# A change to a kernel

A Trainium2 kernel in raw Bass. Each change is traced through the code before it is run; then its result is given, and at the end why.

## The inputs

From the reference program:

~~~python
D_MODEL = 1024
BATCH = 1
SEQ = 512
DEPTH = 1
RWKV_HEADS = 8
RWKV_HEAD = 64
RWKV_WIDTH = RWKV_HEADS * RWKV_HEAD
DECAY_LORA = 64
AAA_LORA = 64
GATE_LORA = 128
RWKV_COLS = 3 * RWKV_WIDTH + DECAY_LORA + AAA_LORA + GATE_LORA
RWKV_SPLITS = [RWKV_WIDTH, 2 * RWKV_WIDTH, 3 * RWKV_WIDTH,
               3 * RWKV_WIDTH + DECAY_LORA, 3 * RWKV_WIDTH + DECAY_LORA + AAA_LORA]
DECAY_SCALE = 0.606531
LN_X_EPS = 64e-5
ATT_HEADS = 8
ATT_HEAD = 64
ATT_WIDTH = ATT_HEADS * ATT_HEAD
ATT_COLS = 3 * ATT_WIDTH
MOBA_BLOCK = 256
MOBA_TOPK = 3
Q_BLOCK = 128
ROPE_THETA = 10000.0
GATE_COLS = 2 * D_MODEL
IN_COLS = RWKV_COLS + ATT_COLS + GATE_COLS
N_GROUPS = 4
EXPERTS_PER_GROUP = 8
N_EXPERTS = N_GROUPS * EXPERTS_PER_GROUP
EXPERT_TOPK = 2
D_EXPERT = D_MODEL // 2
NORM_EPS = 1e-6
NEG_INF = -1e30
kernel_name = 'hybrid_rwkv7_moba_hmoe'
~~~

The reference program's inputs, by name, type and shape:

~~~text
x: float32 [1, 512, 1024]
c: float32 [1, 1024]
w_ada: float32 [1, 1024, 6144]
b_ada: float32 [1, 6144]
ln1_g: float32 [1, 1024]
ln2_g: float32 [1, 1024]
w_in: float32 [1, 1024, 5376]
mu_shift: float32 [1, 1792]
w0: float32 [1, 512]
w_lora_up: float32 [1, 64, 512]
a0: float32 [1, 512]
a_lora_up: float32 [1, 64, 512]
g_lora_up: float32 [1, 128, 512]
k_k: float32 [1, 512]
k_a: float32 [1, 512]
r_k: float32 [1, 8, 64]
lnx_g: float32 [1, 512]
lnx_b: float32 [1, 512]
q_norm_g: float32 [1, 64]
k_norm_g: float32 [1, 64]
w_br_rwkv: float32 [1, 512, 1024]
w_br_moba: float32 [1, 512, 1024]
w_out: float32 [1, 1024, 1024]
w_rg: float32 [1, 1024, 4]
b_rg: float32 [1, 4]
w_re: float32 [1, 1024, 32]
b_re: float32 [1, 32]
w1: float32 [1, 32, 1024, 512]
w3: float32 [1, 32, 1024, 512]
w2: float32 [1, 32, 512, 1024]
~~~

## The kernel

This version passes the check below. Parts that the changes do not touch are left out, as marked.

~~~python
import numpy as np
import concourse.bass as bass
from concourse import mybir
from contextlib import ExitStack
P = 128
SEQ, D = 512, 1024
TT = SEQ // P
KT = D // P
HD = 64
HEADS = 8
W = HEADS * HD
CT = W // P
# ... lines 13 to 24 left out
def shape_constants():
# ... lines 26 to 34 left out
    for n, m in enumerate([1, 2, 4, 8, 16, 32]):
# ... lines 36 to 42 left out
    half = HD // 2
# ... lines 44 to 46 left out
    tiles = lambda a: a.reshape(TT, P, HD).transpose(1, 0, 2).reshape(P, TT * HD)
# ... lines 48 to 56 left out
    parts["centre"] = eye - same / HD
    at, cols = {}, 0
    for k, v in parts.items():
        at[k] = (cols, v.shape[1])
# ... lines 61 to 63 left out
VECS = [("mu_shift", 14)] + [(n, CT) for n in ("w0", "a0", "k_k", "k_a", "r_k", "lnx_g", "lnx_b")] + [("b_ada", 2 * KT), ("ln1_g", KT), ("c", KT)]
VEC_AT = {n: (sum(k for _, k in VECS[:i]), k) for i, (n, k) in enumerate(VECS)}
VEC_COLS = sum(k for _, k in VECS)
def hybrid_layer(nc, A, out):
# ... lines 68 to 71 left out
    with ctx:
# ... lines 73 to 84 left out
        mid_r = sbr("mid_r", [P, 2 * CT * SEQ + TT * 3 * W], f32r)
        tokm_r = sbr("tokm_r", [P, TT, CT, 4, P], f32r)
# ... lines 87 to 92 left out
        bank = [banks[i // 2][:, i % 2, :] for i in range(8)]
# ... lines 94 to 102 left out
        ahat = sb("ahat", [P, CT, SEQ])
        bhat = sb("bhat", [P, CT, SEQ])
        qkv = sb("qkv", [P, TT, 3 * W])
        tokm = sb("tokm", [P, TT, CT, 4, P])
        cols = sb("cols", [P, VEC_COLS + 14 + 4 + 16])
        small = sb("small", [P, 64])
        eps_x, eps2 = small[:, 60:61], small[:, 58:59]
        vec = {n: cols[:, at:at + k] for n, (at, k) in VEC_AT.items()}
        mu, bias1, ln1, c_col = vec["mu_shift"], vec["b_ada"], vec["ln1_g"], vec["c"]
        mu1 = cols[:, VEC_COLS:VEC_COLS + 14]
        col = dict(vec, k_a1=cols[:, VEC_COLS + 14:VEC_COLS + 18])
        mod1 = cols[:, VEC_COLS + 18:VEC_COLS + 34]
        shift1, scale1 = mod1[:, 0:KT], mod1[:, KT:2 * KT]
        one = small[:, 59:60]
        squares = qkv[:, :, 0:D]
        rstd_rows = bhat[:, 0, :]
        turn_bank = (1, 0, 2, 3, 4, 5, 6, 7)
        ADA_ORDER = [0, 2, 1, 3]
        ada_turn = ADA_ORDER.index
        def ada_rows_of(n):
            t, i = ((2, 2), (2, 3), (3, 2), (3, 1))[ada_turn(n)]
            return tokm[:, t, i, :, :].rearrange("p a b -> p (a b)")
        row_heads = small[:, 56:57]
        warm = hT[:, 0, 0:P]
        xp = [ring[:, 2, i, :] for i in range(8)]
        xs = [mod[:, i, :] for i in range(8)]
        lora_wa = tokm[:, 3, 3, :, :].rearrange("p a b -> p (a b)")
        decay_end = sb("decay_end", [P, CT, NCH])
        decay_end2 = sb("decay_end2", [P, TT, HEADS])
        flat = ring[:, :, :, :].rearrange("p s k n -> p (s k n)")
        def group_part(k, at, n, heads=4):
            return flat[:, 3072 * k + at:3072 * k + at + n].rearrange("p (h n) -> p h n", h=heads)
        NG = 4
        FORMS = [flat[:, 3072 * k:3072 * k + 1024].rearrange("p (f h n) -> p f h n", f=4, h=4) for k in range(NG)]
        INV, INVT = ([group_part(k, at, 256) for k in range(NG)] for at in (1024, 1280))
        PP, XX, WU, HH = ([group_part(k, at, n) for k in range(NG)] for at, n in ((1536, 256), (1792, 256), (2048, 512), (2560, 256)))
        GG, QQ = PP, INV
        HH_OF = [flat[:, 6144 * i:6144 * i + 6144].rearrange("p (g n) -> p g n", g=2)[:, :, 2560:2816] for i in range(2)]
        STATE = xs[0].rearrange("p (h n) -> p h n", h=HEADS)
        DECAYS = mod[:, 1:5, :].rearrange("p a n -> p (a n)").rearrange("p (s h n) -> p s h n", s=TT, h=HEADS)
        gqk = zr[:, 12, 0:2 * HD].rearrange("p (a d) -> p a d", a=2)
        ssq = zr[:, 12, 128:192]
# ... lines 145 to 151 stand in the diff
        rsum = zr[:, 13, 0:2 * P].rearrange("p (b n) -> p b n", b=2)
        NUNIT = HEADS // 2 * TT
        tile_of = lambda u: TT - 1 - u % TT
        ln2_bc = zr[:, 8:10, :].rearrange("p a n -> p (a n)")
        merged = zr
        msc = [zr[:, 12 + i, :] for i in range(2)]
        ada_buf = sb("ada_buf", [P, NADA, 512])
        y_squares = ada_buf[:, 1:5, :]
        gn_rows, gn_inverse, lora_g = ada_buf[:, 0, :], ada_buf[:, 1, :], ada_buf[:, 5, :]
        gates = [ada_buf[:, i, :] for i in (2, 3, 4, 2)]
        first.close()
        NSLOT = 3
        w_ring = keep("w_ring", [P, 5, KT * DE])
        picked = keep("picked", [P, 2, D])
        xT = keep("xT", [P, KT, 2 * SLOTS])
        w_ab = keep("w_ab", [P, KT * DE])
        w_qkv = keep("w_qkv", [P, KT * DE])
        silu_a, hid = (keep(n, [SLOTS, DE]) for n in ("silu_a", "hid"))
        hidT = keep("hidT", [P, 4, SLOTS])
        slot_rows = keep("slot_rows", [SLOTS, NPASS], i32)
        row_weight = keep("row_weight", [SLOTS, NPASS])
        now = keep("now", [P, 2], i32)
        passes = keep("passes", [1, 1 + MAXOV], i32)
        pair_slots = keep("pair_slots", [P, NEXP // 2], i32)
        keep("w_pad", [P, 600 + NPASS - NEXP // 2])
        w_tok = keep("w_tok", [P, 2, KT * DE])
        W1_IN = [w_ab[:, :], w_tok[:, 1, :], w_ring[:, 4, :]]
        W3_IN = [w_tok[:, 0, :], w_ring[:, 1, :], w_qkv[:, :]]
        W2_IN = [w_ring[:, 2, :], w_ring[:, 3, :], w_ring[:, 0, :]]
        w13_view = lambda flat: flat.rearrange("p (k n) -> p k n", k=KT)
        w2_view = lambda flat: flat.rearrange("p (k n) -> p k n", k=4)
        h2 = W3_IN[2].rearrange("p (t n) -> p t n", t=TT)
        first_w1 = (ada_buf[:, :, :].rearrange("p k n -> p (k n)"), mod[:, 4:6, :].rearrange("p k n -> p (k n)"))
        ys = mod[0:SLOTS, 2:6, :].rearrange("p (b a) n -> p b (a n)", b=2)
        rt_at = CONST_AT["causal2"][0]
        rt = consts[:, rt_at:rt_at + 1920]
        rt2 = mod[:, 0:2, :].rearrange("p a n -> p (a n)")
        NR = GROUPS + NEXP
        xT_flat = xT[:, :, :].rearrange("p k n -> p (k n)")
        h2T_low = picked[:, :, :].rearrange("p b (a n) -> p (b a) n", n=SEQ)
        h2T_high = [ap.rearrange("p (k n) -> p k n", k=4) for ap in (
            xT_flat[:, 0:512], xT_flat[:, 512:1024], rt[:, 1024:1536], qkv.rearrange("p t n -> p (t n)")[:, 4096:4608])]
# ... lines 194 to 241 left out
        pt_mm, pt_a, pv_mm, pv_out = sem("pt_mm"), sem("pt_a"), sem("pv_mm"), sem("pv_out")
# ... lines 243 to 277 left out
        gn_mm, gn_v, gn_a = sem("gn_mm"), sem("gn_v"), sem("gn_a")
        w_ada = A["w_ada"].rearrange("b p (k n) -> b p k n", k=KT)
        R0, R1, R2, T0, ZR, QF, MF = 0, 1, 2, 3, 5, 6, 7
        flat_of = {R0: ring[:, 0, :, :].rearrange("p k n -> p (k n)"), R1: ring[:, 1, :, :].rearrange("p k n -> p (k n)"),
                   R2: ring[:, 2, :, :].rearrange("p k n -> p (k n)"), T0: tokm[:, 0:2, :, :, :].rearrange("p t c a b -> p (t c a b)"),
                   ZR: zr[:, 0:KT, :].rearrange("p k n -> p (k n)"), QF: qkv[:, :, :].rearrange("p t n -> p (t n)"), MF: mod[:, :, :].rearrange("p a n -> p (a n)")}
        part_of = {R0: ring_r[:, 0, :, :].rearrange("p k n -> p (k n)"), R1: ring_r[:, 1, :, :].rearrange("p k n -> p (k n)"),
                   T0: tokm_r[:, 0:2, :, :].rearrange("p t c q n -> p (t c q n)"),
                   QF: mid_r[:, 2 * CT * SEQ:], MF: mod_r[:, :, :].rearrange("p a n -> p (a n)")}
        FIRST = [("ada", 0, R1), ("ada", 2, T0), ("z", 0, R0), ("z", 1, QF), ("ada", 1, ZR), ("ada", 3, R2), ("z", 2, R1), ("z", 3, R0), ("z", 4, QF),
                 ("att", 0, R1), ("att", 1, R0), ("att", 2, MF), ("att", 3, R1), ("att", 4, R0), ("att", 5, MF)]
        FREE_FOR = {("z", 1): (first_act, TT), ("z", 2): (ada_mm, 1), ("z", 3): (z_mm, 2), ("z", 4): (z_mm, 5), ("att", 0): (z_mm, 8),
                    ("att", 1): (z_mm, 11), ("att", 3): (att_mm, 2), ("att", 4): (att_mm, 4), ("att", 5): (att_mm, 6)}
        BUF_OF = {(kind, n): v for kind, n, v in FIRST}
        NTH_OF = {(kind, n): sum(w == v for _, _, w in FIRST[:i]) + 1 for i, (kind, n, v) in enumerate(FIRST)}
        Z_N = [256] + [384] * 4
        MIX_AT = {("z", n): KT * sum(Z_N[:n]) for n in range(5)}
        MIX_AT.update({("att", n): KT * (sum(Z_N) + 256 * n) for n in range(6)})
        mix_n = lambda kind, n: Z_N[n] if kind == "z" else 256
        def land(eng, kind, n):
            eng.wait_ge(ring_in[BUF_OF[kind, n]], 16 * NTH_OF[kind, n])
        def first_view(kind, n):
            if kind == "ada":
                return flat_of[BUF_OF[kind, n]].rearrange("p (k n) -> p k n", k=KT)
            return flat_of[BUF_OF[kind, n]][:, 0:KT * mix_n(kind, n)].rearrange("p (k n) -> p k n", k=KT)
        def parts_view(kind, n):
            size, buf = KT * mix_n(kind, n), BUF_OF[kind, n]
            lo = part_of[buf][:, 0:size]
            hi = part_of[buf][:, 4096 - 2048:4096] if kind == "att" else part_of[MF][:, 0:size] if buf == R0 else part_of[T0][:, 0:size] if buf == R1 else part_of[QF][:, 3072:3072 + size]
            return tuple(f.rearrange("p (k n) -> p k n", k=KT) for f in (hi, lo))
        items = []
        blocks_of = lambda name, k: A[name].rearrange("b p (k n) -> b p k n", k=k)
        w_gate = blocks_of("w_gate", KT)
        N_BEFORE_MERGE = len(items)
        for b, name in enumerate(("w_br_rwkv", "w_br_moba")):
            items += [(blocks_of(name, CT)[0], mg_mm, KT * (b + 1))]
            items += [(w_gate[2 * b + j], mg_mm, KT * b + 4 * (j + 1)) for j in range(2)]
        items += [(blocks_of("w_out", KT)[j], out_mm, TT * (j + 1)) for j in range(2)]
        slot_of = [2, 4, 3, 0, 4, 1, 4, 0]
        nth_in_slot = [slot_of[:i].count(v) + 1 + sum(w == v for _, _, w in FIRST) for i, v in enumerate(slot_of)]
        last_in_slot = [max([j for j in range(i) if slot_of[j] == v], default=None) for i, v in enumerate(slot_of)]
        def slot_view(i, k=KT):
            return slot_flat(slot_of[i]).rearrange("p (k n) -> p k n", k=k)
        def slot_flat(v, ring=ring, tokm=tokm):
            return (ring[:, v, :, :].rearrange("p k n -> p (k n)") if v < NRING else
                    tokm[:, (0, 2)[v - NRING]:(2, 4)[v - NRING], :, :, :].rearrange("p t c a b -> p (t c a b)"))
        CUT = [(N_BEFORE_MERGE + i, slot, free) for i, slot, free in ((1, 0, 0), (2, 1, 0), (4, 2, KT), (5, 3, KT), (6, 2, KT + 4), (7, 1, 2 * KT))]
        QK_ORDER = (0, 4, 1, 5, 2, 6, 3, 7)
# ... lines 326 to 331 stand in the diff
        CUT_OF = {c[0]: n for n, c in enumerate(CUT)}
        CUT_AFTER = {0: 1, KT - 2: 2, KT + 1: 3, KT + 5: 4}
        Z_CUTS = 2 * 5 + KT + 2 * 6
        z_cut_count = lambda n: 2 * n + (0, 4, KT)[min(n, 2)]
        z_half_count = lambda n, half: ((0, 6), (5, 7))[n][half] if n < 2 else z_cut_count(n) + half
        h_cut_count = lambda k: k + (4 if k >= 4 else 1)
        att_cut_count = lambda n: z_cut_count(5) + 2 * n
        cut_count = lambda n: Z_CUTS + 2 * n + (KT if n == 5 else 0)
        def cut_views(i):
            return tuple(slot_flat(v, ring_r, tokm_r).rearrange("p (k n) -> p k n", k=KT) for v in (CUT[CUT_OF[i]][1], slot_of[i]))
        h_hi, h_lo = x_r[:, :, :], hT_r[:, :, :]
        m_hi, m_lo = hT_r[:, :, :], zr_r[:, 0:KT, :]
        qkv_r = mid_r[:, 2 * CT * SEQ:].rearrange("p (t n) -> p t n", t=TT)
        br_hi = qkv_r[:, :, 0:D]
        y_hi = (zr_r[:, 8:8 + CT, :], qkv_r[:, :, D:D + SEQ])
        y_lo = tuple(mid_r[:, CT * SEQ * b:CT * SEQ * (b + 1)].rearrange("p (k n) -> p k n", k=CT) for b in range(2))
        y_of = (ahat, bhat)
# ... lines 349 to 355 stand in the diff
        ADA_Q = (22, 38, 54, 64)
        block = ctx.enter_context(nc.Block())
        @block.sync
        def _(sp):
            for t in range(TT):
                sp.dma_start(x[:, t, :], A["x"][P * t:P * t + P, :]).then_inc(s_sum[t], 16)
            for kind, n, buf in FIRST:
                if (kind, n) in FREE_FOR:
                    sp.wait_ge(*FREE_FOR[kind, n])
                if kind == "ada":
                    src = w_ada[n]
                else:
                    src = A["w_mix"][:, MIX_AT[kind, n]:MIX_AT[kind, n] + KT * mix_n(kind, n)].rearrange("p (k n) -> p k n", k=KT)
                if (kind, n) == ("ada", 2):
                    sp.dma_start(first_view(kind, n)[:, 0:4, :], src[:, 0:4, :]).then_inc(ring_in[buf], 16)
                    sp.dma_start(first_view(kind, n)[:, 4:KT, :], src[:, 4:KT, :]).then_inc(s_ada2, 16)
                    continue
                sp.dma_start(first_view(kind, n), src).then_inc(ring_in[buf], 16)
                if (kind, n) == ("ada", 3):
                    sp.dma_start(lora_wa[0:64, :], A["w_lora_up"]).then_inc(s_lora_w, 16)
                    sp.dma_start(lora_wa[64:128, :], A["a_lora_up"]).then_inc(s_lora_w, 16)
            sp.wait_ge(att_mm, 12)
            sp.dma_start(lora_g, A["g_lora_up"]).then_inc(s_lora_w, 16)
            def ada_pieces(first, last):
                for q in range(first, last):
                    if q >= NADA:
                        sp.wait_ge(ada_used, q - NADA + 1)
                    n, k = 4 + q // KT, q % KT
                    sp.dma_start(ada_buf[:, q % NADA, :], w_ada[n, :, k, :]).then_inc(ada_ld[q % NADA], 16)
            for i, (src, _, _) in enumerate(items):
                before = last_in_slot[i]
                if before is not None:
                    sp.wait_ge(items[before][1], items[before][2])
                if i == N_BEFORE_MERGE:
                    sp.wait_ge(gn_mm, 1)
                if i == N_BEFORE_MERGE + 2:
                    sp.wait_ge(gn_done, CT)
                    sp.dma_start(w_route[:, :, 0:GROUPS], A["w_rg"].rearrange("(k p) n -> p k n", p=P)).then_inc(s_route_w, 16)
                    sp.dma_start(w_route[:, :, GROUPS:NR], A["w_re"].rearrange("(k p) n -> p k n", p=P)).then_inc(s_route_w, 16)
                    sp.dma_start(b_route[:, 0:GROUPS], A["b_rg"].partition_broadcast(P)).then_inc(s_route_w, 16)
                    sp.dma_start(b_route[:, GROUPS:NR], A["b_re"].partition_broadcast(P)).then_inc(s_route_w, 16)
                    sp.wait_ge(pv_out, NUNIT)
# ... lines 398 to 412 left out
            def load_half(dst, src, half, landed):
                part = slice(2048 * half, 2048 * half + 2048)
                sp.dma_start(dst[:, part], src[:, part]).then_inc(landed, 16)
            def load_w13_parts(e):
                c = e % NSLOT
                for q in range(4):
                    part = slice(1024 * q, 1024 * q + 1024)
# ... lines 420 to 441 left out
            for half, done in enumerate((TT + 3, 2 * TT + 1)):
# ... lines 443 to 457 left out
            for e in (LAST - 1, LAST):
                sp.wait_ge(w2_mm, e - NSLOT + 1)
                landed = w2_part[e - LAST + 1]
                for q in range(len(landed)):
                    part = slice(4096 // len(landed) * q, 4096 // len(landed) * (q + 1))
# ... lines 463 to 493 left out
        def _(act):
# ... lines 495 to 510 left out
            def cut_first(kind, n, half):
                if half == 0:
                    land(act, kind, n)
                ks = slice(4 * half, 4 * half + 4)
# ... lines 515 to 542 left out
            def att_copy(g):
                h, t = g // 2, 2 * (g % 2)
                act.wait_ge(att_mm, g + 1)
                act.activation(qkv[:, t:t + 2, 256 * h:256 * h + 256], bank[4 + g % 3][:, :].rearrange("p (t n) -> p t n", t=2), ACT.Copy).then_inc(att_out, 1)
# ... lines 547 to 639 left out
            for half in range(2):
# ... lines 641 to 654 left out
                            src, dst = a_[:, 256:512], INVT[k]
                        else:
                            src, dst = a_[:, :], group_part(k, 1024, 512, 8)
                        act.activation(dst.rearrange("p h n -> p (h n)"), src, ACT.Copy).then_inc(solve_a[k], 1)
                if half == 0:
                    act.activation(ident_bf, ident, ACT.Copy)
                    act.activation(mask_bf, const("diag_mask"), ACT.Copy)
                for n in range(4):
                    at = 4 * half + n
                    act.wait_ge(out_y, at + 1)
                    act.activation(y_squares[:, :, CH * at:CH * at + CH], bank[2 * n + 1][:, 0:256].rearrange("p (c t) -> p c t", c=CT), ACT.Square)
                    act.activation(ahat[:, :, CH * at:CH * at + CH], bank[2 * n + 1][:, 0:256].rearrange("p (c t) -> p c t", c=CT), ACT.Copy).then_inc(out_a, 1)
            def turned_qk(i):
                j = QK_ORDER[i]
                act.wait_ge(qk_mm, i + 1)
                act.activation((qT, kT)[j // 4][:, j % 4, :], bank[QK_BANK[i]][:, :], ACT.Copy, scale=(1.0 if j // 4 else -HD ** -0.5)).then_inc(qk_a, 1)
            def gate_out(ct):
                act.wait_ge(gn_mm, GN_MM[f"gate{ct}"])
                if ct == 3:
                    act.wait_ge(gn_done, 1)
                act.activation(gates[ct], bank[GATE_BANK[ct]][:, :], ACT.Copy).then_inc(gn_a, 1)
            for i in range(3):
                turned_qk(i)
            act.wait_ge(gn_mm, GN_MM["squares"])
            act.activation(gn_rows, bank[3][:, :], ACT.Sqrt, bias=eps_x, scale=1.0 / HD).then_inc(gn_a, 1)
            turned_qk(3)
            act.activation(small[:, 57:58], one, ACT.Exp)
            def exps(u):
                i, at = tile_of(u), 8 * (u % 4)
                if u >= 3:
                    act.wait_ge(pt_mm, u - 2)
                act.wait_ge(max_v, u + 1)
                for odd in range(2):
                    act.activation(PROB[u % 3][:, odd, 0:P * (i + 1)], banks[u % 2][:, odd, 0:P * (i + 1)], ACT.Exp, bias=stat[:, at + odd:at + odd + 1],
                                   scale=-1.0, accum_out=stat[:, at + 4 + odd:at + 5 + odd]).then_inc(exp_a, 1)
            def turned_probs(u):
                n = P * (tile_of(u) + 1)
                act.wait_ge(pt_mm, u + 1)
# ... lines 693 to 706 stand in the diff
            def cut_branch_weights(b, q):
                if q == 0:
                    ring_wait(act, br_item(b))
                cut_branch(br_hi[:, :, quarter(q)], slot_view(br_item(b), CT)[:, :, quarter(q)])
            exps(0)
            gate_out(0)
            gate_out(1)
            exps(1)
            for u in range(NUNIT):
                turned_probs(u)
                if u + 2 < NUNIT:
                    exps(u + 2)
                if u in GATE_AT:
                    gate_out(GATE_AT[u])
                if u in QK_AT:
# ... lines 722 to 728 stand in the diff
            for j in range(2 * KT):
                act.wait_ge(mg_mm, j + 1)
                if j >= 2:
                    act.wait_ge(mg_v, j - 1)
                act.activation(msc[j % 2], bank[2 + j % 2][:, :], ACT.Sigmoid).then_inc(mg_sig, 1)
                if j >= 4 and j % 2 == 0:
                    ada_copy(2 + j // 2)
                if j == 2:
                    act.wait_ge(pv_out, NUNIT)
                    for k in range(CT):
                        cut_branch(y_hi[1][:, k, :], bhat[:, k, :])
                if j == 5:
                    for q in range(2):
                        cut_branch_weights(1, q)
                if j == KT:
                    for q in range(2, 4):
                        cut_branch_weights(1, q)
                if j in CUT_AFTER:
                    cut_item(CUT_AFTER[j])
            ada_copy(10)
            ada_copy(11)
            for k in range(KT):
                act.wait_ge(mg_v, KT + k + 1)
                if k == 0:
                    act.wait_ge(mg_mm, 2 * KT)
                cut_hi(m_hi[:, k, :], merged[:, k, :])
            cut_item(5)
            def half_square(n, t):
                act.wait_ge(x2_done, TT * n + t + 1)
                if n or t:
                    act.wait_ge(ssq2, TT + 2 * t if n else t)
                act.activation(square_sc, x[:, t, 512 * n:512 * n + 512], ACT.Square,
                               accum_out=ln_stat[:, 4 * n + t:4 * n + t + 1]).then_inc(ssq2, 1)
            def turned_h2(t, n):
                act.wait_ge(h2t_mm, 2 * t + n + 1)
                if (t, n) == (2, 1):
                    act.wait_ge(ssq2, 3 * TT)
                act.activation(h2T_high[t] if n else h2T_low[:, :, P * t:P * t + P], h2t_bank(t, n)[:, :].rearrange("p (k n) -> p k n", k=4), ACT.Copy).then_inc(h2t_a, 1)
# ... lines 767 to 824 left out
        def _(pool):
# ... lines 826 to 831 left out
            pool.wait_ge(prep_done, CT)
            pool.wait_ge(lora_mm, 2 * CT)
# ... lines 834 to 836 left out
            heads = lambda ap: ap.rearrange("p (h d) -> p h d", d=HD)
            for i in range(2 * TT):
                t, q = i // 2, heads(qkv[:, i // 2, W * (i % 2):W * (i % 2) + W])
                seq(pool.tensor_tensor(heads(turn_buf), q, q, ALU.mult))
                n = HD // 2
# ... lines 842 to 846 left out
            pool.tensor_scalar(ssq, ssq, 1.0 / HD, NORM_EPS, ALU.mult, ALU.add).then_inc(ssq_qk, 1)
            pool.wait_ge(rstd_qk, 1)
            pool.wait_ge(s_gqk, 32)
            for i in range(2 * TT):
                t, q = i // 2, heads(qkv[:, i // 2, W * (i % 2):W * (i % 2) + W])
                bc = lambda ap: ap.unsqueeze(1).to_broadcast([P, HEADS, ap.shape[1]])
                cos2, sin2 = (bc(const(n)[:, HD * t:HD * t + HD]) for n in ("cos2", "sin2"))
                seq(pool.tensor_tensor(q, q, ssq[:, 8 * i:8 * i + 8].unsqueeze(2).to_broadcast([P, HEADS, HD]), ALU.mult))
                seq(pool.tensor_tensor(q, q, bc(gqk[:, i % 2, :]), ALU.mult))
                half = HD // 2
                t1 = heads(turn_buf)
                pool.tensor_tensor(t1[:, :, 0:half], q[:, :, half:HD], sin2[:, :, 0:half], ALU.mult)
                seq(pool.tensor_tensor(t1[:, :, half:HD], q[:, :, 0:half], sin2[:, :, half:HD], ALU.mult))
# ... lines 860 to 862 left out
            for ct in range(CT):
# ... lines 864 to 867 left out
            for ct in range(CT):
                y_ = ahat[:, ct, :]
                pool.wait_ge(gn_v, 2 + ct + 1)
# ... lines 871 to 903 left out
        def _(dve):
# ... lines 905 to 929 left out
            halves = lambda ap: ap.rearrange("p (a b i) -> p a b i", a=2, b=2)
            def mod1_half(b):
                dve.wait_ge(ada_mm, ADA_COLS_AT[2 + b])
                seq(dve.tensor_tensor(halves(mod1)[:, :, b, :], halves(bank[0][:, 0:16])[:, :, b, :], halves(bias1)[:, :, b, :], ALU.add))
                c = slice(4 * b, 4 * b + 4)
# ... lines 935 to 946 left out
            def cut_first(kind, n, half):
                hi_, lo_ = parts_view(kind, n)
                ks = slice(4 * half, 4 * half + 4)
# ... lines 950 to 998 left out
            def hats(ct):
# ... lines 1000 to 1002 left out
                seq(dve.tensor_tensor(bhat[:, ct, :], xp[7], xp[3], ALU.mult))
# ... lines 1004 to 1007 left out
            def ended_forms(ct):
# ... lines 1009 to 1011 left out
                dve.tensor_tensor(chunks(xp[1]), chunks(bhat[:, ct, :]), end, ALU.mult)
# ... lines 1013 to 1060 left out
            def masked_forms(half, k):
                dve.wait_ge(solve_mm[k], mm_at(half, "ab"))
                for odd in range(2):
                    dst = FORMS[k][:, :, odd::2, :].rearrange("p (i f) h n -> p i (f h) n", i=2)
                    dve.tensor_tensor(dst, bank[2 * k + odd][:, :].rearrange("p (i f n) -> p i f n", i=2, f=4), causal, ALU.mult).then_inc(solve_v[k], 1)
                dve.wait_ge(solve_v[k], v_at(half, "mo"))
                dve.tensor_tensor(FORMS[k][:, 0], FORMS[k][:, 0], bc4("eye2"), ALU.add).then_inc(solve_v[k], 1)
            def chunk_decays():
                for half in range(2):
                    for c in range(2):
                        ins = dve.tensor_copy(decay_end2[HD * c:HD * c + HD, :, half::2],
                                              decay_end[HD * half:HD * half + HD, :, c::2].rearrange("p t s -> p s t"))
# ... lines 1073 to 1076 left out
            def next_state(half, n):
                at, to = 4 * half + n, slice(HD * (1 - n % 2), HD * (1 - n % 2) + HD)
# ... lines 1079 to 1088 left out
            def queries_added(half, k):
                a_, sc, g = bank[2 * k], 2 * half + k // 2, k % 2
                dve.wait_ge(solve_mm[k], mm_at(half, "q"))
                for c in range(2):
                    rows, toks = slice(HD * c, HD * c + HD), slice(P * sc + CH * c, P * sc + CH * c + CH)
                    for odd in range(2):
                        ins = dve.tensor_tensor(QQ[k][rows, odd::2, :], f4(a_[rows, 256:512])[:, odd::2, :],
                                                zr[HD * odd:HD * odd + HD, 2 * g:2 * g + 2, toks], ALU.add)
# ... lines 1097 to 1119 left out
                    dve.wait_ge(sqrt_qk, 1)
                    dve.reciprocal(ssq, rms_qk).then_inc(rstd_qk, 1)
                    queries_added(0, 1)
                    queries_added(0, 0)
                    next_state(0, 1)
                    queries_added(0, 2)
                    queries_added(0, 3)
                    next_state(0, 2)
                    masked_forms(1, 0)
                    next_state(0, 3)
                    for k in range(1, NG):
                        masked_forms(1, k)
                else:
                    queries_added(1, 0)
                    queries_added(1, 1)
                    next_state(1, 0)
                    queries_added(1, 2)
                    next_state(1, 1)
                    queries_added(1, 3)
                    next_state(1, 2)
            def norm_inverse(half):
                c = slice(256 * half, 256 * half + 256)
                dve.wait_ge(gn_a, 1)
                dve.reciprocal(gn_inverse[:, c], gn_rows[:, c]).then_inc(gn_v, 1)
            def normed(ct):
                dve.wait_ge(gn_mm, GN_MM[f"spread{ct}"])
                dve.scalar_tensor_tensor(ahat[:, ct, :], ahat[:, ct, :], col["lnx_g"][:, ct:ct + 1], bank[7][:, :], ALU.mult, ALU.mult).then_inc(gn_v, 1)
            def row_max(u):
                at = 8 * (u % 4)
                dve.wait_ge(s_mm, u + 1)
                dve.tensor_reduce(stat[:, at:at + 2], banks[u % 2][:, :, 0:P * (tile_of(u) + 1)], AX.X, ALU.min).then_inc(max_v, 1)
            def normalised(u):
                at, n = 8 * (u % 4), P * (tile_of(u) + 1)
                dve.wait_ge(exp_a, 2 * u + 2)
                seq(dve.reciprocal(stat[:, at + 6:at + 8], stat[:, at + 4:at + 6]))
                for odd in range(2):
                    prob = PROB[u % 3][:, odd, 0:n]
                    dve.tensor_scalar(prob, prob, stat[:, at + 6 + odd:at + 7 + odd], None, ALU.mult).then_inc(rsum_v, 1)
# ... lines 1158 to 1167 stand in the diff
                dve.tensor_tensor(dst, src, hi_.bitcast(f32), ALU.subtract).then_inc(br_v, 1)
            def cut_branch_weights(b, q):
                c = quarter(q)
                cut_branch(br_lo(b)[:, :, c], slot_view(br_item(b), CT)[:, :, c], br_hi[:, :, c], 8 * b + q + 1)
            row_max(0)
            norm_inverse(0)
            row_max(1)
            normalised(0)
            norm_inverse(1)
            for u in range(NUNIT):
                if u + 2 < NUNIT:
# ... lines 1179 to 1192 stand in the diff
                if q:
                    dve.wait_ge(ada_used, q)
                else:
                    dve.wait_ge(s_bias2, 16)
                dve.scalar_tensor_tensor(mod[:, n, :], ada_buf[:, q % NADA, :], small[:, 8 + k:9 + k], mod[:, n, :], ALU.mult, ALU.add).then_inc(ada_used, 1)
            for j in range(2 * KT):
                ct = j % KT
                for q in range(4 * j, 4 * j + 4):
                    ada_piece(q)
                dve.wait_ge(mg_sig, j + 1)
                if j < KT:
                    dve.tensor_tensor(merged[:, ct, :], msc[j % 2], bank[j % 2][:, :], ALU.mult).then_inc(mg_v, 1)
                else:
                    seq(dve.tensor_tensor(msc[j % 2], msc[j % 2], bank[j % 2][:, :], ALU.mult))
                    dve.tensor_tensor(merged[:, ct, :], merged[:, ct, :], msc[j % 2], ALU.add).then_inc(mg_v, 1)
                if j == 2:
                    for k in range(CT):
                        cut_branch(y_lo[1][:, k, :], bhat[:, k, :], y_hi[1][:, k, :], 4 + k + 1)
                if j == 5:
                    for q in range(2):
                        cut_branch_weights(1, q)
                if j == KT:
                    for q in range(2, 4):
                        cut_branch_weights(1, q)
                if j in CUT_AFTER:
                    cut_item(CUT_AFTER[j])
            for k in range(KT):
                cut_lo(m_lo[:, k, :], merged[:, k, :], m_hi[:, k, :], cut_count(4) + 2 + k + 1)
            cut_item(5)
            shift2, a2 = (mod[:, i:i + 2, :].rearrange("p a n -> p (a n)") for i in (2, 4))
            dve.wait_ge(s_ln2, 16)
            dve.wait_ge(ada_out, 8)
            seq(dve.scalar_tensor_tensor(a2, a2, 1.0, ln2_bc, ALU.add, ALU.mult))
            dve.wait_ge(s_x, 16)
            out_sc = qkv.rearrange("p t n -> p (t n)")[:, 4096:6144].rearrange("p (i n) -> p i n", i=4)
            def residual(j):
                n, t = j // TT, j % TT
                dve.wait_ge(out_mm, out_count(j))
# ... lines 1231 to 1237 left out
            def norm2(t):
# ... lines 1239 to 1242 left out
                for n in range(2):
                    c = slice(512 * n, 512 * n + 512)
                    dve.scalar_tensor_tensor(h2[:, t, c], h2[:, t, c], ln_stat[:, 12 + t:13 + t], shift2[:, c], ALU.mult, ALU.add).then_inc(h2_v, 1)
            def gained(n, t):
                c = slice(512 * n, 512 * n + 512)
# ... lines 1248 to 1383 left out
            def rows_cut(p):
                for n in range(2):
                    c = slice(512 * n, 512 * n + 512)
# ... lines 1387 to 1435 left out
        def _(pe):
# ... lines 1437 to 1481 left out
            def three_passes(dst, a, b, k, col_a, col_b, nk=KT):
                for n, (i, l) in enumerate(((0, 0), (0, 1), (1, 0))):
                    mm = pe.matmul(dst, a[i][:, k, col_a], b[l][:, k, col_b], start=(k == 0 and n == 0), stop=(k == nk - 1 and n == 2))
                return mm
            def z_part(j, ks):
                item = 0 if j < 2 else 1 + (j - 2) // 3
                at = P * (j if j < 2 else (j - 2) % 3)
                for k in ks:
                    if j == 0:
                        pe.wait_ge(cut_v, h_cut_count(k) + 1)
                    mm = three_passes(z_bank(j)[:, :], parts_view("z", item), (h_hi, h_lo), k, slice(at, at + P), slice(0, SEQ))
                return mm
            def lora(ct):
                for i, rows in enumerate((slice(0, 64), slice(64, 128))):
# ... lines 1496 to 1520 left out
            def att_unit(u):
# ... lines 1522 to 1531 left out
                for k in range(KT):
                    mm = three_passes(bank[4 + g % 3][:, at:at + 256], (h_hi, h_lo), w, k, slice(P * t, P * t + P), slice(0, 256))
# ... lines 1534 to 1589 left out
            pe.wait_ge(prep_done, CT)
            pe.wait_ge(turn_a, TT * CT)
# ... lines 1592 to 1594 left out
            def forms(half, k):
# ... lines 1596 to 1599 left out
                for j in range(2):
                    ct = 2 * (k % 2) + j
                    for f in range(4):
                        for odd, c in ((0, 0), (1, 1), (0, 1), (1, 0)):
                            rows, toks = slice(HD * odd, HD * odd + HD), slice(P * sc + CH * c, P * sc + CH * c + CH)
                            key = (bhat[rows, ct, toks], zr[rows, 4 + ct, toks])[f % 2]
                            query = (ahat[rows, ct, toks], zr[rows, ct, toks])[f // 2]
                            mm = pe.matmul(bank[2 * k + odd][CH * c:CH * c + CH, P * f + CH * j:P * f + CH * j + CH], key, query, start=True, stop=True)
                mm.then_inc(solve_mm[k], 1)
            def solve_step(half, k, ev):
                a_, b_ = bank[2 * k], bank[2 * k + 1]
                sc = 2 * half + k // 2
                for i in range(4):
                    ct, odd = head_of(k, i)
                    hc, at = slice(HD * odd, HD * odd + HD), slice(CH * i, CH * i + CH)
                    for c in range(2):
                        rows = slice(CH * c, CH * c + CH)
# ... lines 1617 to 1619 left out
                        w_, u_ = WU[k][rows, i, 0:HD], WU[k][rows, i, HD:P]
# ... lines 1621 to 1630 left out
                        elif ev == "wu":
                            pe.matmul(b_[rows, P * i:P * i + HD], invt, Ah, start=True, stop=True)
# ... lines 1633 to 1636 left out
                    for c in range(2):
                        rows, other = slice(CH * c, CH * c + CH), slice(CH * (1 - c), CH * (1 - c) + CH)
# ... lines 1639 to 1641 left out
                        elif ev == "wu":
                            mm = pe.matmul(b_[rows, P * i + HD:P * i + P], INVT[k][rows, i, :], XX[k][rows, i, :], start=True, stop=True)
                        elif ev == "gh":
                            mm = pe.matmul(b_[other, at], Bt, WU[k][rows, i, HD:P], start=True, stop=False)
                    if ev == "gh":
                        for c in range(2):
                            rows, other = slice(CH * c, CH * c + CH), slice(CH * (1 - c), CH * (1 - c) + CH)
                            mm = pe.matmul(b_[other, at], tokm[rows, sc, ct, 2, hc], tokm[rows, sc, ct, 0, hc], start=False, stop=True)
                mm.then_inc(solve_mm[k], 1)
            def chain(half, n):
                at, c = 4 * half + n, n % 2
                rows, to = slice(HD * c, HD * c + HD), slice(HD * (1 - c), HD * (1 - c) + HD)
                pe.wait_ge(solve_v[n], v_at(half, "q"))
                pe.wait_ge(chain_v, at)
                for k in (2 * (n // 2), 2 * (n // 2) + 1):
                    pe.wait_ge(solve_v[k], v_at(half, "g"))
                    for i in range(4):
                        h = 4 * (k % 2) + i
                        mm = pe.matmul(bank[2 * n][to, HD * h:HD * h + HD], GG[k][rows, i, :], STATE[rows, h, :], start=True, stop=True)
                mm.then_inc(chain_mm, 1)
            def outputs(half, n):
                at, rows = 4 * half + n, slice(CH * (n % 2), CH * (n % 2) + CH)
# ... lines 1664 to 1666 left out
                for k in (2 * (n // 2), 2 * (n // 2) + 1):
                    if at:
                        pe.wait_ge(solve_v[k], v_at(half, "q"))
                    for j in range(2):
                        ct = 2 * (k % 2) + j
                        dst = [bank[2 * n + 1][HD * odd:HD * odd + HD, CH * ct:CH * ct + CH] for odd in range(2)]
                        for odd in range(2):
                            i = 2 * j + odd
                            pe.matmul(dst[odd], WU[k][rows, i, HD:P], FORMS[k][rows, 2, i, :], start=True, stop=False)
                        for odd in range(2):
                            i = 2 * j + odd
                            mm = pe.matmul(dst[odd], tokm[rows, sc, ct, 0, HD * odd:HD * odd + HD], FORMS[k][rows, 3, i, :], start=False, stop=(at == 0))
                        if at:
                            for odd in range(2):
                                i = 2 * j + odd
                                mm = pe.matmul(dst[odd], STATE[rows, 2 * ct + odd, :], QQ[k][rows, i, :], start=False, stop=True)
# ... lines 1683 to 1731 left out
            def turn_qk(i):
                j = QK_ORDER[i]
                c0 = W * (j // 4) + P * (j % 4)
                for t in range(TT):
                    if i < 2:
                        pe.wait_ge(rope_done, 2 * t + 1 + j // 4)
                    mm = pe.transpose(bank[QK_BANK[i]][:, P * t:P * t + P], qkv[:, t, c0:c0 + P], ident)
# ... lines 1739 to 1741 left out
            def spread_inverse(ct):
                rows = slice(HD * (ct // 2), HD * (ct // 2) + HD)
                for h in range(2):
                    c = 32 * ct + 16 * h
                    mm = pe.matmul(bank[7][HD * h:HD * h + HD, :], ident[rows, c:c + 1].to_broadcast([HD, HD]), gn_inverse[rows, :], start=True, stop=True)
                mm.then_inc(gn_mm, 1)
            turn_qk(0)
            turn_qk(1)
            pe.wait_ge(out_a, NCH - 1)
            turn_qk(2)
            pe.wait_ge(out_a, NCH)
            for ct in range(CT):
                mm = pe.matmul(bank[3][32 * ct:32 * ct + 32, :], const("head_ones")[:, 48:80], y_squares[:, ct, :], start=True, stop=True)
            mm.then_inc(gn_mm, 1)
            turn_qk(3)
            def scores(u):
                p, i = u // TT, tile_of(u)
                pe.wait_ge(qk_a, 2 * (p + 1))
                if u >= 2:
                    pe.wait_ge(exp_a, 2 * (u - 1))
                n, own = P * i, slice(P * i, P * i + P)
                rows = [slice(HD * odd, HD * odd + HD) for odd in range(2)]
                for odd in range(2):
                    pe.matmul(banks[u % 2][:, odd, own], ident_bf, mask_bf, start=True, stop=False)
                for odd in range(2):
                    mm = pe.matmul(banks[u % 2][:, odd, own], qT[rows[odd], p, own], kT[rows[odd], p, own], start=False, stop=True)
                if i:
                    for odd in range(2):
                        mm = pe.matmul(banks[u % 2][:, odd, 0:n], qT[rows[odd], p, own], kT[rows[odd], p, 0:n], start=True, stop=True)
                mm.then_inc(s_mm, 1)
            def turn_probs(u):
                pe.wait_ge(rsum_v, 2 * u + 2)
                if u:
                    pe.wait_ge(pt_a, u)
                for odd in range(2):
                    for kt in range(tile_of(u) + 1):
                        mm = pe.transpose(banks[2][:, odd, P * kt:P * kt + P], PROB[u % 3][:, odd, P * kt:P * kt + P], ident)
                mm.then_inc(pt_mm, 1)
# ... lines 1780 to 1791 stand in the diff
            scores(1)
            pe.wait_ge(s_lora_w, 48)
            output_gate(0)
            pe.wait_ge(qk_a, 3)
            output_gate(1)
            pe.wait_ge(gn_a, 3)
            for u in range(NUNIT):
                if u + 2 < NUNIT:
                    scores(u + 2)
                turn_probs(u)
                if u:
                    weighted(u - 1)
                if u == 0:
                    pe.wait_ge(qk_a, 4)
                    output_gate(2)
                elif u == 1:
                    pe.wait_ge(gn_a, 4)
                    pe.wait_ge(gn_v, 2)
                    spread_inverse(0)
                elif u == 2:
                    pe.wait_ge(gn_v, 3)
                    spread_inverse(1)
                elif u == 3:
                    pe.wait_ge(gn_v, 4)
                    turn_qk(4)
                elif u == 4:
                    pe.wait_ge(qk_a, 5)
                    turn_qk(5)
                elif u == 5:
                    pe.wait_ge(qk_a, 6)
                    turn_qk(6)
                elif u == 6:
                    pe.wait_ge(qk_a, 7)
                    turn_qk(7)
                elif u == 7:
                    pe.wait_ge(qk_a, 8)
                    output_gate(3)
                elif u == 8:
                    pe.wait_ge(gn_a, 5)
                    spread_inverse(2)
                elif u == 9:
                    pe.wait_ge(gn_v, 5)
                    spread_inverse(3)
            weighted(NUNIT - 1)
            def project(j):
# ... lines 1837 to 1840 left out
                if j == 0:
                    pe.wait_ge(gn_done, CT)
                for k in range(CT):
                    mm = three_passes(bank[j % 2][:, :], (br_hi, br_lo(b)), (y_hi[b], y_lo[b]), k, slice(P * ct, P * ct + P), slice(0, SEQ), nk=CT)
                if j == KT - 1:
                    mm.then_inc(br_mm, 1)
            def gate(j):
# ... lines 1848 to 1850 left out
                for k in range(KT):
                    mm = three_passes(bank[2 + j % 2][:, :], cut_views(i), (h_hi, h_lo), k,
                                      slice(P * (ct % 4), P * (ct % 4) + P), slice(0, SEQ))
# ... lines 1854 to 1869 left out
            pe.wait_ge(pv_out, NUNIT)
# ... lines 1871 to 1889 left out
            def out_part(n, t, ks):
                for k in ks:
                    if n == 0 and t == 0:
                        pe.wait_ge(cut_v, cut_count(4) + 2 + k + 1)
                    mm = three_passes(bank[4 + t][:, :], (m_hi, m_lo), cut_views(len(items) - 2 + n), k, slice(P * t, P * t + P), slice(0, 512))
# ... lines 1895 to 2072 left out
def kernel(**inputs):
# ... lines 2074 to 2088 left out
    blocks = [w_in[:, 3 * W:RW_COLS]] + [_np.concatenate([w_in[:, W * a + P * ct:W * a + P * ct + P] for a in (1, 0, 2)], 1) for ct in range(CT)]
# ... lines 2090 to 2103 left out
~~~

## The check

Each version is built for the chip and then run in the instruction-level simulator with its race detector on. The run must end, and the outputs must be finite and agree with the reference within bounds. A version can fail by a data race, a semaphore race, a deadlock, NaN or inf, wrong values, a read of memory that it has not written, or a refusal by the build. The simulator fills memory that was never written with NaN and refuses most reads of bytes that still belong to an earlier tile.

## Change 1, to the kernel above

~~~diff
--- before.py
+++ after.py
@@ -145,7 +145,7 @@
         rms_qk = zr[:, 12, 192:256]
         stat = zr[:, 12, 256:320]
         qT, kT = (tokm[:, i, :, :, :].rearrange("p c a b -> p c (a b)") for i in range(2))
-        PROB = [flat[:, at:at + 1024].rearrange("p (o n) -> p o n", o=2) for at in (4096, 5120, 0)]
+        PROB = [flat[:, at:at + 1024].rearrange("p (o n) -> p o n", o=2) for at in (4096, 5120, 3072)]
         PROBT = [flat[:, 6144 + 1024 * b:7168 + 1024 * b].rearrange("p (o n) -> p o n", o=2) for b in range(2)]
         pair_masks = zr[:, 12, 320:448].bitcast(bf16)
         ident_bf, mask_bf = pair_masks[:, 0:P], pair_masks[:, P:2 * P]
@@ -326,6 +326,8 @@
         QK_BANK = (4, 6, 5, 7, 7, 7, 7, 7)
         QK_AT = {3: 4, 4: 5, 5: 6, 6: 7}
         GATE_BANK = (4, 5, 7, 7)
+        Y_TWO = 11
+        y_bank = lambda u: bank[7] if u >= Y_TWO and u % 2 else bank[6]
         GATE_AT = {0: 2, 7: 3}
         SPREAD_GN_AT = {1: 0, 2: 1, 8: 2, 9: 3}
         GN_MM = {"squares": 1, "gate0": 2, "gate1": 3, "gate2": 4, "spread0": 5, "spread1": 6, "gate3": 7, "spread2": 8, "spread3": 9}
@@ -349,7 +351,8 @@
         br_item = lambda b: N_BEFORE_MERGE + 3 * b
         br_lo = lambda b: ring_r[:, slot_of[br_item(b)], :, :].rearrange("p k n -> p (k n)").rearrange("p (k n) -> p k n", k=CT)
         quarter = lambda q: slice(256 * q, 256 * q + 256)
-        BR_CUT_AT = (10, 11, 12, 13)
+        BR_CUT_AT = (6, 7, 8, 10)
+        GATE_CUT_AT = 12
         Z_TILES = [12, 13] + [4 * a + ct for ct in range(CT) for a in (1, 0, 2)]
         z_bank = lambda j: bank[(4, 5, 6, 7, 3)[j] if j < 5 else 4 + (j - 5) % 3]
         ADA_LD_AT = [0] * (NADA // 2) + [sum(w == v for _, _, w in FIRST) for v in (ZR, QF, MF)]
@@ -693,14 +696,14 @@
                 if u >= 2:
                     act.wait_ge(pv_mm, u - 1)
                 act.activation(PROBT[u % 2][:, :, 0:n], banks[2][:, :, 0:n], ACT.Copy).then_inc(pt_a, 1)
-            def cut_item(n):
+            def cut_item(n, halves=(slice(0, 4), slice(4, 8))):
                 i, _, free = CUT[n]
                 ring_wait(act, i)
                 if n == 2:
                     act.wait_ge(br_mm, 1)
                 elif free:
                     act.wait_ge(mg_mm, free)
-                for half in (slice(0, 4), slice(4, 8)):
+                for half in halves:
                     cut_hi(cut_views(i)[0][:, half, :], slot_view(i)[:, half, :])
             def cut_branch(dst, src):
                 act.activation(dst, src, ACT.Copy).then_inc(br_a, 1)
@@ -722,7 +725,9 @@
                     turned_qk(QK_AT[u])
                 if u in BR_CUT_AT:
                     cut_branch_weights(0, BR_CUT_AT.index(u))
-            cut_item(0)
+                if u == GATE_CUT_AT:
+                    cut_item(0, (slice(0, 4),))
+            cut_item(0, (slice(4, 8),))
             def ada_copy(n):
                 act.wait_ge(ada_mm, n + 5)
                 act.activation(mod[:, n - 4, :], bank[4 + n % 4][:, :], ACT.Copy).then_inc(ada_out, 1)
@@ -1158,10 +1163,11 @@
             def y_att(u):
                 p, i = u // TT, tile_of(u)
                 dve.wait_ge(pv_mm, u + 1)
-                dve.tensor_copy(bhat[:, p, P * i:P * i + P], bank[6][:, 0:P]).then_inc(pv_out, 1)
-            def cut_item(n):
+                dve.tensor_copy(bhat[:, p, P * i:P * i + P], y_bank(u)[:, 0:P]).then_inc(pv_out, 1)
+            def cut_item(n, halves=(0, 1)):
                 i = CUT[n][0]
-                for a, half in enumerate((slice(0, 4), slice(4, 8))):
+                for a in halves:
+                    half = slice(4 * a, 4 * a + 4)
                     cut_lo(cut_views(i)[1][:, half, :], slot_view(i)[:, half, :], cut_views(i)[0][:, half, :], cut_count(n) + a + 1)
             def cut_branch(dst, src, hi_, n):
                 dve.wait_ge(br_a, n)
@@ -1179,14 +1185,16 @@
                     row_max(u + 2)
                 if u + 1 < NUNIT:
                     normalised(u + 1)
+                if u:
+                    y_att(u - 1)
                 if u - 1 in BR_CUT_AT:
                     cut_branch_weights(0, BR_CUT_AT.index(u - 1))
-                if u:
-                    y_att(u - 1)
+                if u - 1 == GATE_CUT_AT:
+                    cut_item(0, (0,))
                 if u in SPREAD_GN_AT:
                     normed(SPREAD_GN_AT[u])
             y_att(NUNIT - 1)
-            cut_item(0)
+            cut_item(0, (1,))
             def ada_piece(q):
                 n, k = q // KT, q % KT
                 dve.wait_ge(ada_ld[q % NADA], 16 * (ADA_LD_AT[q % NADA] + q // NADA + 1))
@@ -1780,12 +1788,14 @@
             def weighted(u):
                 p, i = u // TT, tile_of(u)
                 pe.wait_ge(pt_a, u + 1)
+                if u == Y_TWO:
+                    pe.wait_ge(gn_v, 2 + CT)
                 if u:
-                    pe.wait_ge(pv_out, u)
+                    pe.wait_ge(pv_out, u if u < Y_TWO else u - 1)
                 for kt in range(i + 1):
                     for odd in range(2):
                         v = 2 * W + HD * (2 * p + odd)
-                        mm = pe.matmul(bank[6][HD * odd:HD * odd + HD, 0:P], qkv[:, kt, v:v + HD], PROBT[u % 2][:, odd, P * kt:P * kt + P], start=(kt == 0), stop=(kt == i))
+                        mm = pe.matmul(y_bank(u)[HD * odd:HD * odd + HD, 0:P], qkv[:, kt, v:v + HD], PROBT[u % 2][:, odd, P * kt:P * kt + P], start=(kt == 0), stop=(kt == i))
                 mm.then_inc(pv_mm, 1)
             scores(0)
             pe.wait_ge(gn_a, 1)
~~~

### Trace

1. The diff, in order.
 - `PROB`: the third buffer moves from flat 0 to flat 3072 (1024 columns).
 - `Y_TWO`, `y_bank`: bank 7 for odd u from 11 on, otherwise bank 6.
 - `BR_CUT_AT` becomes (6, 7, 8, 10), and `GATE_CUT_AT` = 12 is new.
 - ACT `cut_item` takes `halves`. Half 0 of item 1 is cut at u = 12 and half 1 after the loop.
 - DVE `y_att` reads `y_bank(u)`, and `cut_item` takes half indices.
 - The DVE loop puts `y_att(u - 1)` before the cuts and adds half 0 at u - 1 = 12. Half 1 follows the loop.
 - PE `weighted` gains a `gn_v` wait, relaxes `pv_out` to u - 1 from u = 11, and writes `y_bank(u)`.

2. Layout. One ring slot is 8 x 512 = 4096 columns, so slot 0 is flat 0..4095, slot 1 is 4096..8191 and slot 2 is 8192..12287. PROB occupies 4096..5119, 5120..6143 and now 3072..4095. PROBT occupies 6144..8191. Nothing overlaps, and the new range ends where PROB[0] starts.

3. Do earlier owners of 3072..4095 still hold it? `FORMS[1]` is flat[3072:4096]; the other group 1 parts begin at 4096. PE last reads FORMS in `outputs(1, n)`. Before the attention part, ACT ran `act.wait_ge(out_y, at + 1)` up to 8, after the last outputs. DVE's writes of FORMS precede those PE reads through `solve_v`. ACT writes PROB[2] first in `exps(2)`, loop trip 0, after that wait. Reuse every third unit still has `act.wait_ge(pt_mm, u - 2)`: at u = 5 it wants 3, so the transposes of unit 2 are done. This closes.

4. Does the early half of the gate cut strike PROB? `CUT[0]` is (item 1, slot 0, free 0), so its hi view is slot 0 and its lo view is slot 4, which is tokm 2:4. Half 0 is k 0..3, flat 0..2047. With PROB[2] at 3072 nothing live lies there: the group 0 forms and inverses ended before `out_y` 8. Half 1 is 2048..4095 and covers PROB[2], whose last user is u = 14. ACT writes it after `turned_probs(15)`, which waited `pt_mm` 16, past the transposes of u = 14. This closes on that wait.

5. Is item 1 in place at u = 12? `slot_of[1]` = 4. The SP loop waits `gn_mm` 1 at i = 0 and only at i = 2 waits `gn_done` and `pv_out` 16, so in the printed lines item 1 is ahead of the wait that would close a cycle with ACT. Lines 398 to 412 are left out. `ring_wait(act, i)` holds the reader until the load lands. `qT, kT` are tokm 0:2, outside slot 4.

6. Counts of the split cut. DVE half a waits `cut_count(n) + a + 1`: Z_CUTS + 1, then Z_CUTS + 2. Between ACT's two halves only u = 13, 14 and 15 run, with no other `cut_hi`; branch cuts use `br_a`. So numbering and order match the former single call. DVE's lo write of half 0 goes in place to tokm 2:4, k 0..3, while ACT's half 1 reads k 4..7: disjoint. Other calls use the defaults, `(0, 1)` on DVE giving slices 0..4 and 4..8.

7. Branch cut from u = 6. `br_hi` is `qkv_r[:, :, 0:D]`, the q and k columns of qkv. Does PE still read these? `turn_qk(7)` is the last reader, issued in PE trip 6. In ACT trip 6, `QK_AT[6]` = 7 runs `turned_qk(7)` with `act.wait_ge(qk_mm, 8)` before `cut_branch_weights(0, 0)`, because the `QK_AT` branch comes first in the loop. All eight transposes are then complete. Pool's rope writes were ordered earlier: for i < 2, PE waited `rope_done` up to 8. V columns start at 1024, so `weighted` reads none of the overwritten bytes. The lo parts go to slot 2, the source slot itself, where no PROB or PROBT lies.
 DVE waits `br_a` 1..4 for the four quarters, in ACT's order at trips 6, 7, 8 and 10. All values match.

8. Bank 7 from u = 11. Earlier users are `turn_qk(7)`, `output_gate(3)` and the four spreads. ACT's reads end with `gate_out(3)`: `gn_a` is 1 + 4 = 5, which PE waits at u == 8 before spread 2. DVE's last read is `normed(3)`. `gn_v` counts two `norm_inverse` and four `normed`, total 6, and `pe.wait_ge(gn_v, 2 + CT)` wants 6. Pool's `2 + ct + 1` tops at 6 as well. The wait stands before the first `weighted` write into bank 7.

9. The relaxed `pv_out`, by hand.
 - u = 10: bank 6, wait 10, unit 9 evacuated.
 - u = 11: bank 7, wait 10, with `gn_v` guarding.
 - u = 12: bank 6, wait 11, unit 10 evacuated.
 - u = 13: bank 7, wait 12, unit 11 evacuated.
 - u = 14: wait 13, unit 12 evacuated.
 - u = 15: wait 14, unit 13 evacuated.
 DVE reads the same `y_bank(u)` after `pv_mm` u + 1. A read of bank 6 beside a write of bank 7 is a different bank, which the Trainium skill's PSUM page says runs clean. The two heads write partitions 0..63 and 64..127, different quadrants, so `start` clears only its own bits.

10. PROBT with `weighted` delayed or early: ACT still waits `pv_mm` u - 1 for its slot of two, unchanged. Afterwards, PE's `pe.wait_ge(pv_out, NUNIT)` precedes the printed `out_part`, so units 14 and 15 are both read before `out_part` uses banks 6 and 7. Lines 1854 to 1869 ahead of it are left out.

11. Deadlock. DVE trip 7 waits on ACT's cut in trip 6; ACT there needs PE's `turn_qk(7)` in trip 6, which needs `qk_a` 7 (ACT trip 5) and `weighted(5)`, whose `pv_out` 5 comes from DVE trip 5. No cycle.
 DVE trip 13 waits for ACT's half 0 in trip 12. ACT trip 12 needs `pt_mm` 13, `pv_mm` 11 and `max_v` 15, the last from DVE trip 12. PE trip 12 runs `weighted(11)`: `pt_a` 12, `pv_out` 10 and `gn_v` 6, the last from DVE trip 9. PE trip 9 issues spread 3 after `gn_v` 5, from DVE trip 8. DVE trip 9 reaches `normed(3)` with `br_a` 3 from ACT trip 8. All point backwards.

12. Moving `y_att` ahead of the cuts only lets `pv_out` rise earlier. Its writes go to `bhat[:, p, ...]`, which no branch weight cut touches. Operands stay VectorE reading one PSUM tensor and ScalarE copying SBUF to SBUF, both legal; no allocation grows.

13. Weighing. The riskiest new accesses are the hi cut over qkv's q and k columns at u = 6, closed by `act.wait_ge(qk_mm, i + 1)` in `turned_qk(7)`, and the first write of bank 7 at u = 11, closed by `pe.wait_ge(gn_v, 2 + CT)`. The move of PROB[2] fits the half split exactly. No fault was found in the printed lines; a small risk stays in the left-out SP and PE lines. The forecast is a pass.

Verdict before the run: it passes the check (chance of passing: 91 in 100).

### Result

The version passed the check.

## Why change 1 passed

A near version failed with a data race:

~~~text
PsumBankConflict: PSUM bank conflict (core 0): DVE READ(banks3) and the earlier PE WRITE(banks3) both use PSUM bank 6, partitions 0-31, and nothing orders them: the earlier instruction is PE instruction #3117 and engine DVE is only synchronized with PE instructions through #3104.
Prior Instruction I-7015 :  PE Matmult wait:S[pt_a]>=2 out=[dt.float32@banks3_set+128:[[1024, 64], [1, 128]]] in=[dt.float32@ring_set+7168:[[12288, 128], [1, 128]], dt.float32@qkv_set+1024:[[6144, 128], [1, 64]]] start_tensor_calc=True stop_tensor_calc=False tile_size=(128, 64) tile_position=(0, 0) 
[cut]
~~~

From that version to this one:

~~~diff
--- before.py
+++ after.py
@@ -327,4 +327,6 @@
         QK_AT = {3: 4, 4: 5, 5: 6, 6: 7}
         GATE_BANK = (4, 5, 7, 7)
+        Y_TWO = 11
+        y_bank = lambda u: bank[7] if u >= Y_TWO and u % 2 else bank[6]
         GATE_AT = {0: 2, 7: 3}
         SPREAD_GN_AT = {1: 0, 2: 1, 8: 2, 9: 3}
@@ -1162,5 +1164,5 @@
                 p, i = u // TT, tile_of(u)
                 dve.wait_ge(pv_mm, u + 1)
-                dve.tensor_copy(bhat[:, p, P * i:P * i + P], bank[6][:, P * (u % 2):P * (u % 2) + P]).then_inc(pv_out, 1)
+                dve.tensor_copy(bhat[:, p, P * i:P * i + P], y_bank(u)[:, 0:P]).then_inc(pv_out, 1)
             def cut_item(n, halves=(0, 1)):
                 i = CUT[n][0]
@@ -1787,10 +1789,12 @@
                 p, i = u // TT, tile_of(u)
                 pe.wait_ge(pt_a, u + 1)
-                if u >= 2:
-                    pe.wait_ge(pv_out, u - 1)
+                if u == Y_TWO:
+                    pe.wait_ge(gn_v, 2 + CT)
+                if u:
+                    pe.wait_ge(pv_out, u if u < Y_TWO else u - 1)
                 for kt in range(i + 1):
                     for odd in range(2):
                         v = 2 * W + HD * (2 * p + odd)
-                        mm = pe.matmul(bank[6][HD * odd:HD * odd + HD, P * (u % 2):P * (u % 2) + P], qkv[:, kt, v:v + HD], PROBT[u % 2][:, odd, P * kt:P * kt + P], start=(kt == 0), stop=(kt == i))
+                        mm = pe.matmul(y_bank(u)[HD * odd:HD * odd + HD, 0:P], qkv[:, kt, v:v + HD], PROBT[u % 2][:, odd, P * kt:P * kt + P], start=(kt == 0), stop=(kt == i))
                 mm.then_inc(pv_mm, 1)
             scores(0)
~~~

The easiest place to break is the PSUM bank that takes the weighted values. From u = 11 the wait is relaxed to `pe.wait_ge(pv_out, u if u < Y_TWO else u - 1)`, so PE may write unit u while DVE still copies unit u - 1. That is safe only because `y_bank(u)` then alternates: odd units in bank 7, even ones in bank 6. The wait for u - 1 covers units up to u - 2, from u = 12 the last to use the same bank; at u = 11 no earlier unit has used bank 7.

The near version relaxed the wait for every u from 2 and kept both units in `bank[6]`, separated only by `P * (u % 2)` columns. Its message shows that case: a PE Matmult writing `banks3_set+128` after `S[pt_a]>=2`, which fits u = 1, where the near version had no `pv_out` wait at all. DVE's read of bank 6, likely `y_att(0)`, is not ordered with it. Disjoint columns do not help. The rule comes from the message and from the PSUM page alike: accesses are kept apart by bank and quadrant, not by address.

Bank 7 has earlier users, the last being `normed(3)` on DVE. `pe.wait_ge(gn_v, 2 + CT)` wants 6, which is two `norm_inverse` plus four `normed`, before the first write there at u = 11.

On a chip. No chip run of this version is shown, and a pass in the simulator leaves that open.

The trace in hindsight. The forecast was right. Steps 8 and 9 decided it: the `gn_v` count of 6 and the walk from u = 10 to 15, where every wait covers the previous user of the same bank. The near version's message supports step 9's reliance on different banks rather than different columns. Step 8's list of bank 7's earlier users is short: `QK_BANK` and `GATE_BANK` also put `turn_qk(3)` to `turn_qk(6)` and `output_gate(2)` there. ACT reads those before `gate_out(3)`, so the step's conclusion stands.

Some closings rested on unprinted lines: step 5 on SP lines 398 to 412 and the body of `ring_wait`, step 10 on the PE lines before `pe.wait_ge(pv_out, NUNIT)`. The pass settles these for the simulator, along with the move of `PROB[2]` and the early half cut of item 1.

To carry over. When a wait is loosened so that a matmul may write one unit while another engine reads the last, check that the two units lie in different PSUM banks (or quadrants), since disjoint columns of one bank still collide, and that the added bank's earlier readers are waited for.
